# A change to a kernel

A Trainium2 kernel in Tile. Each change is traced through the code before it is run; then its result is given, and at the end why.

## The inputs

From the reference program:

~~~python
D_MODEL = 1024
BATCH = 1
SEQ = 512
DEPTH = 1
ATTN_HEADS = D_MODEL // 256
ATTN_HEAD_DIM = 64
ATTN_V_DIM = 2 * ATTN_HEAD_DIM
ATTN_QK_WIDTH = ATTN_HEADS * 2 * ATTN_HEAD_DIM
ATTN_V_WIDTH = ATTN_HEADS * ATTN_V_DIM
Q_BLOCK = 128
NEG_INF = -1e30
REL_BUCKETS = 32
REL_MAX_DISTANCE = 128
SSM_GROUP_CH = 16
SSM_WIDTH = D_MODEL // 2
SSM_GROUPS = SSM_WIDTH // SSM_GROUP_CH
SSM_STATE = 64
SSM_DT_MIN = 1e-3
SSM_DT_MAX = 1e-1
SSM_EIG_MAX_RE = -1e-4
N_BRANCHES = 2
SPLIT_Q = ATTN_QK_WIDTH
SPLIT_K = SPLIT_Q + ATTN_QK_WIDTH
SPLIT_V = SPLIT_K + ATTN_V_WIDTH
SPLIT_U = SPLIT_V + SSM_WIDTH
IN_WIDTH = SPLIT_U + N_BRANCHES * D_MODEL
MOE_GROUPS = 4
MOE_EXPERTS_PER_GROUP = 8
MOE_EXPERTS = MOE_GROUPS * MOE_EXPERTS_PER_GROUP
MOE_TOP_K = 2
MOE_D_FF = D_MODEL // 2
MOE_BLOCK = 256
NORM_EPS = 1e-6
SUBLN_EPS = 1e-5
kernel_name = 'hybrid_diffattn_s5_hiermoe_block'
~~~

The reference program's inputs, by name, type and shape:

~~~text
x: float32 [1, 512, 1024]
c: float32 [1, 1024]
w_ada: float32 [1, 1024, 6144]
b_ada: float32 [1, 6144]
norm1_g: float32 [1, 1024]
w_in: float32 [1, 1024, 4096]
rel_bias: float32 [32, 4]
lambda_q1: float32 [1, 64]
lambda_k1: float32 [1, 64]
lambda_q2: float32 [1, 64]
lambda_k2: float32 [1, 64]
subln_g: float32 [1, 128]
ssm_lambda_re: float32 [1, 32, 64]
ssm_lambda_im: float32 [1, 32, 64]
ssm_log_step: float32 [1, 32]
ssm_b_re: float32 [1, 32, 64, 16]
ssm_b_im: float32 [1, 32, 64, 16]
ssm_c_re: float32 [1, 32, 16, 64]
ssm_c_im: float32 [1, 32, 16, 64]
ssm_d: float32 [1, 32, 16]
w_glu: float32 [1, 512, 1024]
w_proj_attn: float32 [1, 512, 1024]
w_proj_ssm: float32 [1, 512, 1024]
w_out: float32 [1, 1024, 1024]
norm2_g: float32 [1, 1024]
w_router_group: float32 [1, 1024, 4]
b_router_group: float32 [1, 4]
w_router_expert: float32 [1, 4, 1024, 8]
b_router_expert: float32 [1, 4, 8]
w_expert_in: float32 [1, 32, 1024, 1024]
w_expert_out: float32 [1, 32, 512, 1024]
final_g: float32 [1024]
~~~

## The kernel

This version passes the check below. Parts that the changes do not touch are left out, as marked.

~~~python
import math
from contextlib import ExitStack
import concourse.bass as bass
import concourse.tile as tile
from concourse import mybir
from concourse._compat import with_exitstack
F32 = mybir.dt.float32
F32R = mybir.dt.float32r
BF16 = mybir.dt.bfloat16
I32 = mybir.dt.int32
AF = mybir.ActivationFunctionType
OP = mybir.AluOpType
AX = mybir.AxisListType
PSUM = bass.MemoryType.PSUM
DRAM = bass.MemoryType.DRAM
T, D = 512, 1024
KC = D // 128
NT = T // 128
NE = 32
CAP = 64
H = 4
NST = 16
MAGIC = 12582912.0
TWO_PI = 2.0 * math.pi
# ... lines 25 to 28 left out
LAMBDA_INIT = 0.8 - 0.6 * math.exp(-0.3 * 0)
SUBLN_EPS = 1e-5
LN2_HI = 0.693359375
LN2_LO = math.log(2.0) - LN2_HI
NWS = 4
NWH = 4
RING = 17
FREED = [*range(4, 17), 0, 1, 2, 3]
FA, FB = 3, 3
XG = {0: 0, 1: 1, 3: 2, 5: 3}
GIVE = [(), (), (0, ), (1, ), (2, 3), (4, ), (5, ), (6, 7)]
COL = {"c": 0, "bada": 8, "g1": 24, "subg": 32, "lre": 33, "lim": 49, "ls": 65, "dsk": 81, "ident": 85, "sel": 213}
NCOL = 217
CST = {"iota": 0, "ustr": 512, "tri": 640, "tri4": 704, "i64": 720, "tok": 784, "m32": 792}
NCST = 824
def _ap(t, off, pat):
    a = t[:] if not isinstance(t, bass.AP) else t
    return bass.AP(tensor=a.tensor, offset=a.offset + off, ap=pat)
@with_exitstack
def hybrid_block(ctx: ExitStack, tc: tile.TileContext, x, cols, cst, ada_a, ada_b, b_rows, bc_rows, lamv, relb,
                 onehot, units, rw, rb, bpad, cpad, w_ein, w_eout, out, dbg=None):
    nc = tc.nc
    V, S, G, TE = nc.vector, nc.scalar, nc.gpsimd, nc.tensor
    dbg = dbg or {}
    def dump(name, t):
        if name in dbg:
            nc.sync.dma_start(dbg[name], t)
    per = ctx.enter_context(tc.tile_pool(name="per", bufs=1))
    psum = ctx.enter_context(tc.tile_pool(name="psum", bufs=1, space=PSUM))
    dram = ctx.enter_context(tc.tile_pool(name="dram", bufs=1, space=DRAM))
    def bank(i, shape=(128, 512), name=None):
        return psum.tile(list(shape), F32, tag=f"b{i}", name=name or f"bank{i}")
    p1 = ExitStack()
    late = p1.enter_context(tc.tile_pool(name="late", bufs=1))
    split = p1.enter_context(tc.tile_pool(name="split", bufs=1))
    early = p1.enter_context(tc.tile_pool(name="early", bufs=1))
    mid = p1.enter_context(tc.tile_pool(name="mid", bufs=1))
    def t1(tag, shape, dt=F32, name=None):
        pool = late if tag[:-1] == "tmp" else mid if tag[:-1] in ("BT", "CT", "sgA", "xs") else early
        return pool.tile(list(shape), dt, tag=tag, name=name or tag)
    def tt(o, a, b, op, eng=None):
        return (eng or V).tensor_tensor(o, a, b, op=op)
    def ts(o, a, s1, op0, s2=None, op1=None, eng=None):
        (eng or V).tensor_scalar(o, a, s1, s2, op0=op0, **({"op1": op1} if op1 is not None else {}))
    def stt(o, a, s, b, op0, op1, **k):
        V.scalar_tensor_tensor(o, a, s, b, op0=op0, op1=op1, **k)
    def f32(a):
        return a.bitcast(F32)
    colt = per.tile([128, NCOL], F32, name="colt")
    nc.sync.dma_start(colt, cols)
    xs = [per.tile([128, D], F32, name=f"X{i}", tag=f"X{i}") for i in range(NT)]
    for i in range(NT):
        nc.sync.dma_start(xs[i], x[i * 128:(i + 1) * 128, :])
    cstt = per.tile([128, NCST], F32, name="cstt")
# ... lines 83 to 85 left out
    def col(name, n=1, off=0):
        return colt[:, COL[name] + off:COL[name] + off + n]
    def const(name, v, dt=F32, shape=(128, 1)):
        t = per.tile(list(shape), dt, name=name)
        V.memset(t, v)
        return t
    eps6 = const("eps6", 1e-6)
    halfpi = const("halfpi", math.pi / 2)
    NU = 52
    wu, wst, gate1 = {}, {}, []
    def load(u):
        if u not in wst:
            wst[u] = mid.tile([128, 1024], F32, tag="WS", bufs=NWS, name=f"ws{u}")
            nc.sync.dma_start(wst[u], units[u])
    def unit(u):
# ... lines 101 to 107 left out
        hi = split.tile([128, 1024], F32R, tag="WH", bufs=NWH, name=f"wh{u}")
        lo = split.tile([128, 1024], F32R, tag="WL", bufs=NWH, name=f"wl{u}")
# ... lines 110 to 113 left out
    def ahead(u):
        for v in range(u, min(u + 2, NU)):
            unit(v)
    def blk(b, n=1):
        if b % 8 == 0:
            ahead(b // 8)
        hi, lo = unit(b // 8)[(b % 8) // 4]
        o = 128 * (b % 4)
        return hi[:, o:o + 128 * n], lo[:, o:o + 128 * n]
    def mm3(o, w, xx, start, stop, w_first=True):
        wh, wl = w
        xh, xl = xx
        prs = ((wh, xh), (wh, xl), (wl, xh))
        for i, (a, b) in enumerate(prs):
            if not w_first:
                a, b = b, a
            TE.matmul(o, a, b, start=start and i == 0, stop=stop and i == 2)
    def mm3x(o, st, mv, start, stop):
        (sh, sl), (mh, ml) = st, mv
        for i, (a, b) in enumerate(((sh, mh), (sh, ml), (sl, mh))):
            TE.matmul(o, a, b, start=start and i == 0, stop=stop and i == 2)
    cact = early.tile([128, KC], F32, name="cact")
    S.activation(cact, col("c", 8), AF.Silu)
    c32 = early.tile([128, KC, 32], F32, name="c32")
    V.tensor_copy(c32, cact[:, :, None].to_broadcast([128, KC, 32]))
    def sl(t, i):
        return t[:, i]
    def pair(shape=(128, 2, 512), name="pair"):
        return psum.tile(list(shape), F32, tag="b23", name=name)
    def two(i, name):
        if i == 0:
            return [bank(0, name=name), bank(1, name=name)]
        t = pair(name=name)
        return [t[:, 0], t[:, 1]]
    prm = early.tile([128, 32, NST], F32, name="prm")
    names = ("lr", "st", "mag", "ang", "k", "r", "ar", "sn", "cs", "are", "aim", "fh", "fl", "f4h", "f4l", "den", "nr",
             "cor", "coi", "t0", "t1", "mag4", "c1i", "c2r", "c2i", "c3r", "c3i", "c4r", "c4i")
    P_ = {n: prm[:, i] for i, n in enumerate(names)}
    lre, lim, lst = col("lre", NST), col("lim", NST), col("ls", NST)
    ki = early.tile([128, NST], I32, name="ki")
    def exp_(o, v, k, r):
        ts(r, v, -87.0, OP.max, 88.0, OP.min)
        ts(k, r, 1.0 / math.log(2.0), OP.mult, MAGIC, OP.add)
        ts(k, k, -MAGIC, OP.add)
        stt(r, k, -LN2_HI, r, OP.mult, OP.add)
        stt(r, k, -LN2_LO, r, OP.mult, OP.add)
        ts(o, r, 1.0 / 5040, OP.mult)
        for f in (720, 120, 24, 6, 2, 1):
            stt(o, o, 1.0 / f, r, OP.add, OP.mult)
        ts(ki, k, 127.0, OP.add)
        ts(ki, ki, 23, OP.logical_shift_left)
        stt(o, o, 1.0, ki.bitcast(F32), OP.add, OP.mult)
    def params_a():
        p = P_
        ts(p["lr"], lre, -1e-4, OP.min)
        exp_(p["st"], lst, p["k"], p["t1"])
        tt(p["t0"], p["lr"], p["st"], OP.mult)
        exp_(p["mag"], p["t0"], p["k"], p["t1"])
        tt(p["ang"], lim, p["st"], OP.mult)
# ... lines 173 to 218 left out
    def w32(a, t0, n):
        return a[:, t0:t0 + n, None].to_broadcast([128, n, 32])
    def rsqrt(o, v, tmp):
        ts(o.bitcast(I32), v.bitcast(I32), -0.5, OP.mult, 1597463007.0, OP.add)
        for _ in range(3):
            stt(tmp, o, -0.5, v, OP.mult, OP.mult)
            tt(tmp, tmp, o, OP.mult)
            stt(o, tmp, 1.5, o, OP.add, OP.mult)
    st4 = per.tile([128, 4, NT], F32, name="st4")
# ... lines 228 to 236 left out
    tx = [late.tile([128, 512], F32, tag="mag", bufs=2, name="tx") for i in range(2)]
    BE = [[], []]
    CA = [[t1(f"{a}T{i}", [128, NST // 2, 4, 32], name="CA") for i in range(2)] for a in "BC"]
    G_ = []
    def cmul(o_re, o_im, a_re, a_im, b_re, b_im, tmp):
        tt(o_re, a_re, b_re, OP.mult)
        tt(tmp, a_im, b_im, OP.mult)
        tt(o_re, o_re, tmp, OP.subtract)
        tt(o_im, a_re, b_im, OP.mult)
        tt(tmp, a_im, b_re, OP.mult)
        tt(o_im, o_im, tmp, OP.add)
    def load_bc():
        nc.sync.dma_start(bp, bpad)
    def powers(o, src_, key, m, q, half, tmp):
        t0, n = NST // 2 * half, NST // 2
        a, b = (w32(P_[f"{key}{m}{w}"], t0, n) for w in "ri")
        x_, y_ = (src_[:, ri].rearrange("p (t h) -> p t h", h=32)[:, t0:t0 + n] for ri in range(2))
        cmul(o[0][:, :, q], o[1][:, :, q], a, b, x_, y_, tmp.rearrange("p (t h) -> p t h", h=32)[:, :n])
    def setup_b(half):
        for tg in (("gate2", "xs1"), ("X2", "X3"))[half]:
            pool = mid if tg == "xs1" else per
            BE[half].append(pool.tile([128, NST // 2, 4, 32], F32, tag=tg, name="BE"))
        for q in range(4):
            powers(BE[half], bp, "k", 3 - q, q, half, tx[0])
    def setup_c():
        c0 = per.tile([128, 2, 512], F32, tag="X1", name="c0")
        nc.sync.dma_start(c0, cpad)
        ts(c0[:, 1], c0[:, 1], -1.0, OP.mult)
        return c0
    def setup_g(c0, half):
# ... lines 267 to 275 left out
        gt = late.tile([128, 2, 128], F32, tag="mag", bufs=2, name="gt")
# ... lines 277 to 282 left out
        for c in range(2):
            i = 2 * half + c
            g = per.tile([128, 4, 4, 32], F32, tag=("P0", "rt")[c], name="G") if half else t1(f"v{2 + c}", [128, 4, 4, 32], name="G")
# ... lines 286 to 291 left out
    def bT(a, c):
        return a[:, 4 * c:4 * c + 4][:, :, None].to_broadcast([128, 4, 128])
# ... lines 294 to 309 left out
    hh, hl = (per.tile([128, KC, T], F32R, tag=a, name=a) for a in ("hh", "hl"))
    def hT(k):
        return hh[:, k], hl[:, k]
    ADA_TAGS = [["sgA0", "sgA1", "xs0", "xs1"], [("k0", "k1"), ("k2", "k3"), ("v0", "v1"), ("v2", "v3")],
# ... lines 314 to 339 left out
    gsc = early.tile([128, 4, 2, 2], F32, name="gsc")
    def mod_quarter(cc):
# ... lines 342 to 348 left out
        row = early.tile([128, 128], F32, tag="mrow", name="mrow")
# ... lines 350 to 357 left out
    def xpose_x(k):
        xTp[k] = bank(7, name="xT")
        for i in range(NT):
            TE.transpose(xTp[k][:, i * 128:(i + 1) * 128], xs[i][:, k * 128:(k + 1) * 128], ident)
    def make_h(k):
        g = gsc[:, k // 2, 0, k % 2:k % 2 + 1]
        s_ = gsc[:, k // 2, 1, k % 2:k % 2 + 1]
        hf = late.tile([128, T], F32, tag="hf", bufs=2, name="hf")
        S.activation(hT(k)[0], xTp[k], AF.Identity, scale=g, bias=s_)
        S.activation(hf, xTp[k], AF.Identity, scale=g, bias=s_)
        tt(hT(k)[1], hf, f32(hT(k)[0]), OP.subtract)
    acc = two(0, "acc0") + two(1, "acc2") + [bank(m, name=f"acc{m}") for m in (4, 5)]
    def group0(k):
        for m in range(6):
            mm3(acc[m], blk(6 * k + m), hT(k), k == 0, k == KC - 1)
# ... lines 373 to 385 left out
    setup_b(0)
    table(0)
    setup_b(1)
    uT = []
    for c in range(4):
        t = t1(f"u{c}", [128, T])
        S.copy(t, acc[c])
        uT.append(t)
    qT, kT, vt = [None] * 4, [None] * 4, [None] * 4
    def q_evac(h, ps):
        qT[h] = t1(f"q{h}", [128, T])
        S.activation(qT[h], ps, AF.Copy, scale=0.125)
    q_evac(0, acc[4])
    q_evac(1, acc[5])
    dump("u", uT[0])
    dump("q", qT[0])
    flip = [0]
    def abank(name="acc"):
        flip[0] ^= 1
        return bank(flip[0], name=name)
    def in_chunk(b0):
        ps = abank()
        for k in range(KC):
            mm3(ps, blk(b0 + k), hT(k), k == 0, k == KC - 1)
            tick()
        return ps
    def do_qk(m):
        ps = in_chunk(48 + 8 * m)
        if m < 2:
            q_evac(2 + m, ps)
        else:
            kT[m - 2] = t1(f"k{m - 2}", [128, T], name=f"kT{m - 2}")
            S.copy(kT[m - 2], ps)
    def do_v():
        ps = [bank(b, name="vps") for b in (0, 1, 5, 6)]
        for k in range(KC):
            xh, xl = hT(k)
            vw = blk(96 + 4 * k, 4)
            for i in range(NT):
                tk = slice(i * 128, (i + 1) * 128)
                mm3x(ps[i], (xh[:, tk], xl[:, tk]), vw, k == 0, k == KC - 1)
                tick()
        for i in range(NT):
            vt[i] = t1(f"v{i}", [128, T], name=f"vt{i}")
            S.copy(vt[i], ps[i])
    SGS = ["BT0", "BT1", "CT0", "CT1"]
    SGA = ["sgA0", "sgA1", "xs0", "xs1"]
    thA, thS = [None] * 4, [None] * 4
    def gate_steps(br, m):
        lst_, tg = ((thA, SGA[m // 2]), (thS, SGS[m // 2]))[br]
        ps = abank()
        for k in range(KC):
            mm3(ps, blk(128 + 64 * br + 8 * m + k), hT(k), k == 0, k == KC - 1)
            yield
        if m % 2 == 0:
            lst_[m // 2] = t1(tg, [128, 2, T], name=f"th{br}{m}")
        S.activation(lst_[m // 2][:, m % 2], ps, AF.Tanh, scale=0.5)
    ygh, ygl = [None] * 4, [None] * 4
    U, W, c0 = {}, {}, setup_c()
    def ssm_in(c):
        U[c] = t1(f"v{c % 2}", [128, 4, 128], name="us")
        for j in range(4):
            for q in range(4):
                S.copy(U[c][32 * q:32 * q + 32, j], uT[c][32 * j:32 * j + 32, q::4])
        W[c] = t1("AD0", [128, 2, 4, 128], name="W")
        ps = pair((128, 2, 4, 128), "bt")
        for ri in range(2):
            for j in range(4):
                b = BE[c // 2][ri][:, 4 * (c % 2) + j].rearrange("p q h -> p (q h)")
                TE.transpose(ps[:, ri, j], b, ident)
            S.copy(W[c][:, ri], ps[:, ri])
    def ssm_rotate(c):
        z = per.tile([128, 2, 4, 128], F32, tag="X0", name="z")
        bu = pair((128, 2, 4, 128), "bu")
        for ri in range(2):
            for j in range(4):
                TE.matmul(bu[:, ri, j], W[c][:, ri, j], U[c][:, j], start=True, stop=True)
        m12 = t1("tmp0", [128, 2, 4, 128], name="m12")
        m34 = t1("tmp1", [128, 2, 4, 128], name="m34")
        cs, sn = cosT[c], sinT[c]
        tt(m12[:, 0], bu[:, 0], cs, OP.mult)
        tt(m34[:, 1], bu[:, 0], sn, OP.mult)
        tt(m12[:, 1], bu[:, 1], sn, OP.mult)
        tt(m34[:, 0], bu[:, 1], cs, OP.mult)
        tt(z[:, 0], m12[:, 0], m12[:, 1], OP.add)
        tt(z[:, 1], m34[:, 0], m34[:, 1], OP.subtract)
        return z
    def ssm_scan(c, z):
        mg = late.tile([128, 4, 128], F32, tag="mag", bufs=2, name="mag")
        V.tensor_copy(mg, bT(P_["mag4"], c))
        V.memset(mg[:, :, 0:1], 0.0)
        mgf = mg.rearrange("p j b -> p (j b)")
        for ri in range(2):
            v = z[:, ri].rearrange("p j b -> p (j b)")
            V.tensor_tensor_scan(v, mgf, v, 0.0, op0=OP.mult, op1=OP.add)
    def ssm_back(c, z):
        x_ = t1("xs0", [128, 2, 4, 128], name="xri")
        V.memset(x_[:, :, :, 0:1], 0.0)
        m12 = t1("tmp0", [128, 2, 4, 128], name="m12")
        m34 = t1("tmp1", [128, 2, 4, 128], name="m34")
        cs, sn = cosT[c], sinT[c]
        tt(m12[:, 0], z[:, 0], cs, OP.mult)
        tt(m12[:, 1], z[:, 1], sn, OP.mult)
        tt(m34[:, 0], z[:, 1], cs, OP.mult)
        tt(m34[:, 1], z[:, 0], sn, OP.mult)
        for ri, m, op in ((0, m12, OP.subtract), (1, m34, OP.add)):
            tt(x_[:, ri, :, 1:128], m[:, 0, :, 0:127], m[:, 1, :, 0:127], op)
        return x_
    def ssm_y(c, x_):
        yp = bank(4, (128, 4, 128), "yp")
        for j in range(4):
            for ri in range(2):
                TE.matmul(yp[:, j], CA[c // 2][ri][:, 4 * (c % 2) + j].rearrange("p q h -> p (q h)"), x_[:, ri, j], start=ri == 0,
                          stop=False)
            TE.matmul(yp[:, j], G_[c][:, j].rearrange("p q h -> p (q h)"), U[c][:, j], start=False, stop=True)
        f = late.tile([128, T], F32, tag="hf", bufs=2, name="yf")
        for j in range(4):
            for p in range(4):
                S.activation(f[32 * j:32 * j + 32, p::4], yp[32 * p:32 * p + 32, j], AF.Gelu_apprx_tanh)
        ygh[c] = t1(f"u{c}", [128, T], F32R, name=f"ygh{c}")
        ygl[c] = t1(f"cos{c}", [128, T], F32R, name=f"ygl{c}")
        S.copy(ygh[c], f)
        tt(ygl[c], f, f32(ygh[c]), OP.subtract)
    def ssm_steps():
        z, x_ = None, None
        ssm_in(0)
        for c in range(4):
            z = ssm_rotate(c)
            if c + 1 < 4:
                ssm_in(c + 1)
            yield
            ssm_scan(c, z)
            yield
            if c:
                ssm_y(c - 1, x_)
                bias_load(c - 1)
                yield
            x_ = ssm_back(c, z)
            yield
            if c == 0:
                for p in range(4):
                    for half in range(2):
                        powers(CA[half], c0, "c", p + 1, p, half, tx[1])
                        yield
                for half in range(2):
                    setup_g(c0, half)
                    yield
            if c + 1 < 4:
                table(c + 1)
                yield
        ssm_y(3, x_)
        bias_load(3)
        yield
    mrd = dram.tile([4, D], F32, name="mrd")
    mvb = {}
    AD_TAGS = ["sgA0", "sgA1", "gate2", "X1"]
    def ada_unit(i):
        r, k = i // 8, i % 8
        if k == 0:
            mvb[r] = bank(7, (128, 256), name="mvb")
        tg = AD_TAGS[i % (2 if i < 16 else 4)]
        st = (mid if tg[:3] == "sgA" else per).tile([128, 1024], F32, tag=tg, name="adaw")
        nc.sync.dma_start(st, ada_b[i])
        for j in range(4):
            TE.matmul(mvb[r][32 * j:32 * j + 32], c32[:, k], st[:, 256 * j:256 * j + 256], start=k == 0, stop=k == KC - 1,
                      skip_group_check=True)
        if k == 7:
            mr = early.tile([128, 256], F32, tag="mr", name="mr")
            nc.sync.dma_start(mr, _ap(b_rows, r * D, [[256, 4], [0, 32], [1, 256]]))
            tt(mr, mvb[r], mr, OP.add)
            nc.sync.dma_start(mrd[r:r + 1].rearrange("o (j n) -> (o j) n", j=4), mr[0:128:32])
    oht = mid.tile([33, 640], F32, tag="WS", bufs=NWS, name="oht")
    rbt = early.tile([33, H], F32, name="rbt")
    nc.sync.dma_start(oht, onehot)
    nc.sync.dma_start(rbt, relb)
    lamt = early.tile([128, 4, 64], F32, name="lamt")
    nc.sync.dma_start(lamt, _ap(lamv, 0, [[0, 128], [64, 4], [1, 64]]))
    tv = mid.tile([4, 640], F32, tag="WS", bufs=NWS, name="tv")
    for j in range(2):
        ps = bank(5 + j, (4, 320), "tvp")
        TE.matmul(ps, rbt, oht[:, 320 * j:320 * j + 320], start=True, stop=True)
        S.copy(tv[:, 320 * j:320 * j + 320], ps)
    tvd = dram.tile([4, 640], F32, name="tvd")
    nc.sync.dma_start(tvd, tv)
    bsd = dram.tile([H, 128, T], F32, name="bsd")
    nc.sync.dma_start(bsd, _ap(tvd, 127, [[640, H], [-1, 128], [1, T]]))
    Bt = {}
    def bias_load(h):
        Bt[h] = t1(f"sin{h}", [128, T], name=f"B{h}")
        nc.sync.dma_start(Bt[h], bsd[h])
    lmt = per.tile([128, 8], F32, name="lmt")
    for j in range(2):
        V.tensor_tensor_reduce(lamt[:, 2 * j], lamt[:, 2 * j], lamt[:, 2 * j + 1], 1.0, 0.0, OP.mult, OP.add,
                               lmt[:, j:j + 1])
    S.activation(lmt[:, 2:4], lmt[:, 0:2], AF.Exp)
    stt(lmt[:, 4:5], lmt[:, 2:3], LAMBDA_INIT, lmt[:, 3:4], OP.add, OP.subtract)
    nlam = lmt[:, 5:6]
    ts(nlam, lmt[:, 4:5], -1.0, OP.mult)
    g08 = lmt[:, 6:7]
    ts(g08, col("subg"), 1.0 - LAMBDA_INIT, OP.mult)
    NSTEP, NSSM, NADA = 112,29,84
    steps = ssm_steps()
    done = [0]
    def tick():
        n = done[0]
        done[0] += 1
        if n >= NSTEP:
            return
        if (n + 1) * NSSM // NSTEP > n * NSSM // NSTEP:
            next(steps, None)
        if n < NADA and (n + 1) * 32 // NADA > n * 32 // NADA:
            ada_unit(n * 32 // NADA)
    for m in range(6):
        do_qk(m)
    do_v()
    for m in range(4):
        for _ in gate_steps(0, m):
            tick()
    yah, yal = [None] * 4, [None] * 4
    pps, sms, wTs, pvs, r0s, ofs = {}, {}, {}, {}, {}, {}
    def attn_scores(h, qb):
        if qb == 0:
            r0s[h] = early.tile([128, 5 * NT], F32, tag="r0", bufs=2, name="r0")
        n = 128 * (qb + 1)
        pp = pps[h, qb] = per.tile([128, 2, T], F32, tag=f"X{qb}", name="pp")
        sm = early.tile([128, 8], F32, tag="sm", bufs=4, name="sm")
        ps = two(1, "sc")
        for m in range(2):
            r = slice(64 * m, 64 * m + 64)
            TE.matmul(ps[m][:, :n], qT[h][r, 128 * qb:128 * qb + 128], kT[h][r, :n], start=True, stop=True)
        for m in range(2):
            V.tensor_tensor_reduce(pp[:, m, :n], ps[m][:, :n], Bt[h][:, T - n:], 1.0, -3e38, OP.add, OP.max, sm[:, m:m + 1])
        ts(sm[:, 2:4], sm[:, 0:2], -1.0, OP.mult)
        for m in range(2):
            S.activation(pp[:, m, :n], pp[:, m, :n], AF.Exp, bias=sm[:, 2 + m:3 + m], accum_out=sm[:, 4 + m:5 + m])
        V.reciprocal(sm[:, 6:8], sm[:, 4:6])
        stt(sm[:, 7:8], sm[:, 4:5], sm[:, 7:8], nlam, OP.mult, OP.mult)
        stt(pp[:, 0, :n], pp[:, 1, :n], sm[:, 7:8], pp[:, 0, :n], OP.mult, OP.add)
        sms[h, qb] = sm
    def attn_turn(h, qb):
        tp = bank(7, (128, 4, 128), "wtp")
        for kb in range(qb + 1):
            TE.transpose(tp[:, kb], pps[h, qb][:, 0, 128 * kb:128 * kb + 128], ident)
        wTs[h, qb] = t1(f"tmp{qb % 2}", [128, NT, 128], name="wT")
        S.copy(wTs[h, qb][:, :qb + 1], tp[:, :qb + 1])
    def attn_values(h, qb):
        if qb == 0:
            pvs[h] = bank(4 + h % 2, (128, NT, 128), "pv")
            ofs[h] = late.tile([128, NT, 128], F32, tag="mag", bufs=2, name="of")
        r0 = r0s[h]
        for kb in range(qb + 1):
            TE.matmul(pvs[h][:, qb], wTs[h, qb][:, kb], vt[kb][:, 128 * h:128 * h + 128], start=kb == 0, stop=kb == qb)
        S.activation(ofs[h][:, qb], pvs[h][:, qb], AF.Copy, scale=sms[h, qb][:, 6:7])
        V.tensor_tensor_reduce(scr2, ofs[h][:, qb], ofs[h][:, qb], 1.0, 0.0, OP.mult, OP.add, r0[:, 4 + qb:5 + qb])
    def attn_norm(h):
        r0 = r0s[h]
        ts(r0[:, 4:8], r0[:, 4:8], 1.0 / 128, OP.mult, SUBLN_EPS, OP.add)
        rsqrt(r0[:, 8:12], r0[:, 4:8], r0[:, 12:16])
        for qb in range(NT):
            ts(ofs[h][:, qb], ofs[h][:, qb], r0[:, 8 + qb:9 + qb], OP.mult)
    def attn_out(h):
        tp = bank(6, (128, NT, 128), "otp")
        for qb in range(NT):
            TE.transpose(tp[:, qb], ofs[h][:, qb], ident)
        f = late.tile([128, T], F32, tag="hf", bufs=2, name="of")
        yah[h] = t1(f"q{h}", [128, T], F32R, name=f"yah{h}")
        yal[h] = t1(f"k{h}", [128, T], F32R, name=f"yal{h}")
        tpf = tp.rearrange("p a b -> p (a b)")
        S.activation(yah[h], tpf, AF.Copy, scale=g08)
        ts(f, tpf, g08, OP.mult)
        dump(f"o{h}", f)
        tt(yal[h], f, f32(yah[h]), OP.subtract)
    ysh, ysl = [None] * 4, [None] * 4
    def fill_steps():
        for br, m in [(0, m) for m in range(4, 8)] + [(1, m) for m in range(8)]:
            for _ in gate_steps(br, m):
                yield
        for i in range(4):
            pl, pg = two(i % 2, "plg")
            for o, ps in ((0, pg), (4, pl)):
                for k in range(4):
                    mm3(ps, blk(256 + 8 * i + o + k), (ygh[k], ygl[k]), k == 0, k == 3)
                    yield
                if ps is pg:
                    th = late.tile([128, T], F32, tag="mag", bufs=2, name="thg")
                    S.activation(th, pg, AF.Tanh, scale=0.5)
            f = late.tile([128, T], F32, tag="hf", bufs=2, name="ysf")
            stt(f, th, 1.0, pl, OP.add, OP.mult)
            dump(f"ysf{i}", f)
            ysh[i] = t1(f"v{i}", [128, T], F32R, name=f"ysh{i}")
            ysl[i] = t1(f"sin{i}", [128, T], F32R, name=f"ysl{i}")
            S.copy(ysh[i], f)
            tt(ysl[i], f, f32(ysh[i]), OP.subtract)
    fills = fill_steps()
    def fill(n):
        for _ in range(n):
            next(fills, None)
    scr2 = early.tile([128, 128], F32, name="scr2")
    seq = [(h, qb) for h in range(H) for qb in range(NT)]
    NA = len(seq)
    with tc.manual_schedule(engines={mybir.EngineType.PE}):
        for t in range(NA + 3):
            if 2 <= t < NA + 2:
                attn_values(*seq[t - 2])
                if t % 4 == 1:
                    attn_norm(t // 4 - 1)
            if t < NA:
                attn_scores(*seq[t])
            fill(FA)
            if t == 1:
                for _ in steps:
                    pass
            if 1 <= t < NA + 1:
                attn_turn(*seq[t - 1])
            if t >= 4 and t % 4 == 2:
                attn_out(t // 4 - 1)
            fill(FB)
        for _ in fills:
            pass
    xs = [per.tile([128, D], F32, name=f"x1_{i}", tag=f"X{i}") for i in range(NT)]
    for i in range(NT):
        nc.sync.dma_start(xs[i], x[i * 128:(i + 1) * 128, :])
    gate1.append(t1("tmp0", [128, D], name="gate1"))
    g2s = t1("tmp1", [128, D], name="g2s")
    sh2 = [late.tile([128, T], F32, tag="mag", bufs=2, name=f"sh2{i}") for i in range(2)]
    g2row = mid.tile([128, D], F32, tag="WS", bufs=NWS, name="g2row")
    nc.sync.dma_start(g2row, _ap(bc_rows, 0, [[0, 128], [1, D]]))
    nc.sync.dma_start(gate1[0], _ap(mrd, 0, [[0, 128], [1, D]]))
    for q in range(2):
        nc.sync.dma_start(sh2[q], _ap(mrd, D + T * q, [[0, 128], [1, T]]))
    nc.sync.dma_start(g2s, _ap(mrd, 2 * D, [[0, 128], [1, D]]))
    rows16 = per.tile([16, 128], F32, name="rows16")
    nc.sync.dma_start(rows16[0:8], _ap(mrd, 3 * D, [[128, 8], [1, 128]]))
    nc.sync.dma_start(rows16[8:16], bc_rows[1:2].rearrange("o (j c) -> (o j) c", c=128))
    stt(g2s, g2s, 1.0, g2row, OP.add, OP.mult)
    mh, ml = (per.tile([128, NT, D], F32R, tag=a, name=b) for a, b in (("hh", "mh"), ("hl", "ml")))
    for i in range(4):
        m2s = []
        for m in (2 * i, 2 * i + 1):
            pA, pS = two(m % 2, "pAS")
            for k in range(4):
                mm3(pA, blk(288 + 8 * m + k), (yah[k], yal[k]), k == 0, k == 3)
            for k in range(4):
                mm3(pS, blk(288 + 8 * m + 4 + k), (ysh[k], ysl[k]), k == 0, k == 3)
            a = t1(f"u{m % 2}", [128, T], name="ma")
            b = t1(f"u{2 + m % 2}", [128, T], name="mb")
            m2 = t1(f"cos{m % 4}", [128, T], name="m2")
            stt(a, thA[i][:, m % 2], 1.0, pA, OP.add, OP.mult)
            stt(b, thS[i][:, m % 2], 1.0, pS, OP.add, OP.mult)
            stt(m2, b, 0.5, a, OP.mult, OP.add)
            dump(f"m2_{m}", m2)
            m2s.append(m2)
        for j in range(2):
            cs = slice(256 * i + 128 * j, 256 * i + 128 * j + 128)
            v = m2s[j].rearrange("p (i t) -> p i t", t=128)
            S.activation(mh[:, :, cs], v, AF.Copy, scale=0.5)
            stt(ml[:, :, cs], v, 0.5, f32(mh[:, :, cs]), OP.mult, OP.subtract)
    rwt = late.tile([128, KC, 36], F32, name="rwt")
    nc.sync.dma_start(rwt, rw)
    crow = late.tile([128, 36], F32, name="crow")
    nc.sync.dma_start(crow, _ap(rb, 0, [[0, 128], [1, 36]]))
    ubf = late.tile([128, 128], BF16, name="ubf")
    V.tensor_copy(ubf, cstt[:, CST["ustr"]:CST["ustr"] + 128])
    obf = per.tile([128, 128], BF16, name="obf")
    V.memset(obf, 1.0)
    Msum = [per.tile([128, NE], BF16, name=f"Ms{i}") for i in range(NT)]
    Rm = per.tile([128, NT, NE], F32, name="Rm")
    Cw = per.tile([128, NT, NE], F32, name="Cw")
    cwt = per.tile([128, NT, NE // 2, 6], F32R, name="cwt")
    nx = per.tile([128, NT, 8], F32, name="nx")
    rt, nrt = per.tile([128, 592], F32, tag="rt", name="rt"), [0]
    def part(n, *sh_):
        a = rt[:, nrt[0]:nrt[0] + n]
        nrt[0] += n
        names = "abc"[:len(sh_)]
        return a.rearrange(f"p ({' '.join(names)}) -> p {' '.join(names)}", **dict(zip(names, sh_)))
    La = part(NT * 36, NT, 36)
    rk32 = part(NT * 32, NT, 4, 8)
    oga = part(NT * 4, NT, 4)
    zz = part(8 * NT, 8, NT)
    e4 = part(NT * 4, NT, 4)
    o1, o2 = (part(NT * 32, NT, 32) for _ in range(2))
    Ma = per.tile([128, NT, 4, 8], BF16, name="Ma")
    Ma2 = Ma.rearrange("p t g e -> p t (g e)")
    tri8 = cstt[:, CST["tri"]:CST["tri"] + 64].rearrange("p (i j) -> p i j", j=8)
    tri4 = cstt[:, CST["tri4"]:CST["tri4"] + 16].rearrange("p (i j) -> p i j", j=4)
    h2h, h2l, xg_ = ([None] * NT for _ in range(3))
    def n_(i, j):
        return nx[:, i, j:j + 1]
    def inv_norm(i, s_):
        v, y, t = n_(i, 4), n_(i, 5), n_(i, 6)
        S.activation(t, s_, AF.Sqrt, bias=eps6, scale=1.0 / D)
        ts(v, s_, 1.0 / D, OP.mult, 1e-6, OP.add)
        V.reciprocal(y, t)
        stt(t, y, -0.5, v, OP.mult, OP.mult)
        tt(t, t, y, OP.mult)
        stt(n_(i, 7), t, 1.5, y, OP.add, OP.mult)
        return n_(i, 7)
    def rank_of(rk, v, n, g, tri):
        sh_ = [128, g, n, n]
        d, e = (late.tile(sh_, BF16, tag=f"{a}{n}", name=a) for a in ("gt", "eq"))
# ... lines 787 to 796 left out
    def x1_part(i, c0, n, ps):
# ... lines 798 to 802 left out
        elif c0:
            if i < NT - 1:
                xg_[i] = per.tile([128, D], F32, tag="gate2", name="xg")
# ... lines 806 to 813 left out
    def mtile(k, i):
        ks = slice(128 * k, 128 * k + 128)
        return mh[:, i, ks], ml[:, i, ks]
    turned, nturn, last = {}, [0], []
    def turn(src_, key):
        nturn[0] ^= 1
        tp = bank(7, (128, 4, 128), "h2tp") if nturn[0] else pair((128, 8, 128), "h2tp")
        n = src_.shape[1] // 128
        for k in range(n):
            TE.transpose(tp[:, k], src_[:, 128 * k:128 * k + 128], ident)
        turned[key] = late.tile([128, 4, 128], F32, tag="hf", bufs=2, name="h2T")
        S.copy(turned[key][:, :n], tp[:, :n])
    def logits(lp, key, c0, n, start=True, stop=True):
        for k in range(n // 128):
            TE.matmul(lp, turned[key][:, k], rwt[:, c0 // 128 + k], start=start and k == 0, stop=stop and k == n // 128 - 1,
                      skip_group_check=True)
    P0 = per.tile([128, NT, 2, CAP], F32R, tag="P0", name="P0")
    lp4 = bank(6, (128, NT + 1, 72), "lp4")
    lps = [lp4[:, i, :36] for i in range(NT + 1)]
    def stage_t(i, c0=0, n=T):
        turn(xg_[i][:, c0:c0 + n], (i, c0))
    def stage_l(i, c0=None, n=T):
        L = La[:, i]
# ... lines 837 to 851 left out
        rk4 = late.tile([128, 1, 4], F32, tag="rk4", name="rk4")
# ... lines 853 to 870 left out
    def stage_r(i):
        M = Ma[:, i].rearrange("p g e -> p (g e)")
# ... lines 873 to 886 left out
    def xg_mm(xg, P, i, order=((0, 0), (0, 1), (1, 0), (1, 1))):
        for q, w in order:
            TE.matmul(xg[q], P[:, i].rearrange("p a b -> p (a b)"), (h2h, h2l)[w][i][:, 512 * q:512 * q + 512],
                      start=i == 0 and w == 0, stop=i == NT - 1 and w == 1)
    def weights():
        lg = La[:, :, 0:4]
        def z3(j, n):
            return zz[:, j][:, :, None].to_broadcast([128, NT, n])
# ... lines 895 to 922 left out
    cf = per.tile([128, 1], F32, name="cf")
    ci = per.tile([128, 1], I32, name="ci")
# ... lines 925 to 928 left out
    def stage_x(i):
        xg_mm(xg0, P0, i, ((0, 0), (1, 0), (0, 1), (1, 1)))
# ... lines 931 to 965 left out
    p2 = ctx.enter_context(tc.tile_pool(name="p2", bufs=1, reuse_waits="tile"))
    p2r = ctx.enter_context(tc.tile_pool(name="p2r", bufs=1, reuse_waits="tile"))
    NP = NE // 2
    ring = {}
    nring = [-1]
    def slot(name, n=None, t=F32):
        if n is None:
            n = nring[0] = nring[0] + 1
        return p2r.tile([128, 2, D], t, tag=f"r{FREED[n % RING]}", name=name)
# ... lines 975 to 977 left out
        def rows(p, w, k0, k1):
            for k in range(k0, k1):
                t = slot("w")
                nc.sync.dma_start(t, w[2 * p:2 * p + 2, 128 * k:128 * k + 128].rearrange("e p f -> p e f"))
                ring[p].append(t)
# ... lines 983 to 1004 left out
    def halves(dst, src_):
        n = dst.shape[1] // 2
        last[:] = [e(dst[:, n * j:n * j + n], src_[:, n * j:n * j + n]) for j, e in enumerate((V.tensor_copy, S.copy))]
    def xpose(dst, src_, n, b, fast=False):
        for q in range(0, n, 4):
            tp = bank(b + (q // 4) % 2, (128, 4, 128), "xtp")
            for k in range(4):
                TE.transpose(tp[:, k], src_[:, 128 * (q + k):128 * (q + k) + 128], ident)
            if fast:
                halves(dst[:, q:q + 4], tp)
            else:
                (S.copy if q else V.tensor_copy)(dst[:, q:q + 4], tp)
    def chosen(p):
        if p == 0:
            return P0
        P = p2.tile([128, NT, 2, CAP], F32R, tag="P", name="P")
        tt(P, i64[:, None, None, :].to_broadcast([128, NT, 2, CAP]),
           Rm[:, :, 2 * p:2 * p + 2, None].to_broadcast([128, NT, 2, CAP]), OP.is_equal)
        return P
    def rows_out(xg, fast=False):
        xsb = p2.tile([128, D], F32, tag="xsb", name="xsb")
        for q in range(2):
            if fast:
                halves(xsb[:, 512 * q:512 * q + 512], xg[q])
            else:
                (S.copy if q else V.tensor_copy)(xsb[:, 512 * q:512 * q + 512], xg[q])
        return xsb
    def rows_turn(xsb, fast=False):
        xT = p2.tile([128, KC, 128], F32, tag="xT", name="xT")
        xpose(xT, xsb, KC, 6, fast)
        return xT
    def places(p, P):
# ... lines 1037 to 1039 left out
        ws = p2.tile([128, 8], F32, tag="ws", bufs=3, name="ws")
# ... lines 1041 to 1045 left out
        PT = p2.tile([128, T], F32R, tag="PT", bufs=2, name="PT")
        ts(PT, iota, ws[:, 7:8], OP.is_equal)
        disp[p] = (None, ws, PT)
    def act(hid, a=None):
        if a is None:
            a = p2.tile([128, 512], F32, tag="yf", name="sa")
        S.activation(a, hid[0], AF.Silu)
        tt(a, a, hid[1], OP.mult)
        return a
    def act_turn(a, hT_=None):
        if hT_ is None:
            hT_ = p2.tile([128, 4, 128], F32, tag="hT", name="hT")
        xpose(hT_, a, 4, 7)
        return hT_
    def weigh(p, yb, q, n=512, tiles=None):
        yf, yh, yl = tiles or (p2.tile([128, 512], t, tag=a, name=a)[:, :n]
                               for a, t in (("yf", F32), ("yh", F32R), ("yl", F32R)))
        stt(yf, yb, disp[p][1][:, 6:7], gate2[:, n * q:n * q + n], OP.mult, OP.mult)
        S.copy(yh, yf)
        tt(yl, yf, f32(yh), OP.subtract)
        return yh, yl
    def give(p, y, i, q, b, n=512):
        cs = slice(n * q, n * q + n)
        ps = bank(b, name="cb")[:, :n]
        for w, a in enumerate(y):
            PT = disp[p][2][:, 128 * i:128 * i + 128]
            TE.matmul(ps, PT if len(y) == 2 else f32(PT), a, start=w == 0, stop=w == len(y) - 1)
        tt(xs[i][:, cs], xs[i][:, cs], ps, OP.add)
    def hid_mm(p, hid, xT, k):
        for q in range(2):
            for e in range(2):
                TE.matmul(hid[q][64 * e:64 * e + 64], xT[:, k, 64 * e:64 * e + 64], ring[p][k][:, e, 512 * q:512 * q + 512],
                          start=k == 0, stop=k == KC - 1, skip_group_check=True)
    def yb_mm(p, yb, hT_, f):
        for q in range(2):
            for e in range(2):
                TE.matmul(yb[q][64 * e:64 * e + 64], hT_[:, f, 64 * e:64 * e + 64],
                          ring[p][8 + f][:, e, 512 * q:512 * q + 512], start=f == 0, stop=f == 3,
                          skip_group_check=True)
    def overflow():
        cov = p2.tile([128, NT, NE], F32, tag="P", name="cov")
        ts(cov, Rm, CAP - 1000.0, OP.is_ge)
        tt(cov, cov, Cw, OP.mult)
        covd = dram.tile([NE, 128, NT], F32, name="covd")
        for i in range(NT):
            nc.sync.dma_start(covd[:, :, i].rearrange("e p -> p e"), cov[:, i])
        with tc.For_i(0, NE) as e:
            cv = p2.tile([128, NT], F32, tag="cv", name="cv")
            nc.sync.dma_start(cv, covd[bass.ds(e, 1)].rearrange("e p t -> p (e t)"))
            for i in range(NT):
                xsb = slot("oxs", free[0] + 2)[:, 0]
                tt(xsb, f32(h2h[i]), f32(h2l[i]), OP.add)
                xT = p2.tile([128, KC, 128], F32, tag="xT", name="oxT")
# ... lines 1099 to 1116 left out
                for q in range(2):
                    cs = slice(512 * q, 512 * q + 512)
                    yf = p2.tile([128, 512], F32, tag="yf", name="oyf")
                    stt(yf, yb[q], cv[:, i:i + 1], gate2[:, cs], OP.mult, OP.mult)
                    tt(xs[i][:, cs], xs[i][:, cs], yf, OP.add)
    for i in range(RING):
        p2r.tile([128, 2, D], F32, tag=f"r{i}", name="low")
# ... lines 1124 to 1126 left out
    gate2 = per.tile([128, D], F32, tag="gate2", name="gate2")
    fg = [per.tile([128, 512], F32, tag=a, name="fg") for a in ("P0", "rt")]
    def to_all(dst, r, q):
        ps = bank(6 + q, name="row")
        for j in range(4):
            TE.matmul(ps[:, 128 * j:128 * j + 128], ident[0:16, 8 * r + 4 * q + j:8 * r + 4 * q + j + 1].to_broadcast([16, 128]), rows16,
                      start=True, stop=True, skip_group_check=True)
        S.copy(dst, ps)
    xT = rows_turn(rows_out(xg0, True), True)
    P = P0
    for p in range(NP - 1):
# ... lines 1138 to 1142 left out
        for k in range(KC):
# ... lines 1144 to 1147 left out
            if p == NP - 2 and k in XG:
                if k == 0:
                    P = chosen(p + 1)
# ... lines 1151 to 1155 left out
        if p == 0:
            with tc.issue_after(last[0].ins), tc.issue_after(last[1].ins):
                weights()
                P = chosen(1)
            places(0, P0)
        if p < NP - 2:
            if p:
                P = chosen(p + 1)
# ... lines 1164 to 1214 left out
    def give4(q, i):
        give(NP - 1, ys[q], i, q, 4 + i, 256)
        if q:
            cs = slice(256 * q * (q > 1), 256 * q + 256)
            S.activation(fo[i][:, 1, cs], xs[i][:, cs], AF.Square, accum_out=nx[:, q, i:i + 1])
        if q == 1:
            tt(fo[i][:, 0, :512], xs[i][:, :512], fg[0], OP.mult, eng=G)
# ... lines 1222 to 1246 left out
_INS = []
def _layout(inputs):
# ... lines 1249 to 1251 left out
    L = {}
# ... lines 1253 to 1255 left out
    def colv(v):
        return v.reshape(-1, 128).T
    def states(v):
        return v.reshape(NST, 2, 64).transpose(1, 2, 0).reshape(128, NST)
# ... lines 1260 to 1270 left out
    L["cst"] = np.concatenate([
        np.tile(iot, (128, 1)), np.triu(np.ones((128, 128), f), 1),
        np.tile(np.tril(np.ones((8, 8), f), -1).reshape(1, 64), (128, 1)),
        np.tile(np.tril(np.ones((4, 4), f), -1).reshape(1, 16), (128, 1)), np.tile(iot[:64] - 1000, (128, 1)), tok,
        np.tile(np.eye(32, dtype=f), (4, 1))], 1)
# ... lines 1276 to 1294 left out
    def kblocks(m):
        return [m[:, :, 128 * j:128 * j + 128].transpose(0, 1, 2) for j in range(m.shape[2] // 128)]
# ... lines 1297 to 1301 left out
    def bym(mat):
        for m in range(mat.shape[2] // 128):
            for kc in range(mat.shape[0]):
                blocks.append(mat[kc, :, 128 * m:128 * m + 128])
# ... lines 1306 to 1344 left out
def kernel(**inputs):
    import numpy as np
    import concourse.bacc as bacc
    from concourse.bass_utils import run_bass_kernel_spmd
    arrays = _layout(inputs)
    nc = bacc.Bacc("TRN2", target_bir_lowering=False, num_devices=1, dynamic_dma_scratch_size=1024)
    args = [nc.dram_tensor(k, a.shape, mybir.dt.from_np(a.dtype), kind="ExternalInput").ap() for k, a in arrays.items()]
    o = nc.dram_tensor("out", (T, D), F32, kind="ExternalOutput").ap()
    with tile.TileContext(nc, schedule_with_timeline_sim=True) as tc:
        hybrid_block(tc, *args, o)
    r = run_bass_kernel_spmd(nc, [arrays], core_ids=[0])
    return r.results[0]["out"].reshape(1, T, D)
~~~

## The check

Each version is built for the chip and then run in the instruction-level simulator with its race detector on. The run must end, and the outputs must be finite and agree with the reference within bounds. A version can fail by a data race, a semaphore race, a deadlock, NaN or inf, wrong values, a read of memory that it has not written, or a refusal by the build. The simulator fills memory that was never written with NaN and refuses most reads of bytes that still belong to an earlier tile. Tile gives a tile its slot at its first write; tiles of one tag take their slots in the order in which the code first writes them, while other ready work may be reordered; a deadlock over slots is found when the kernel is built.

## Change 1, to the kernel above

~~~diff
--- before.py
+++ after.py
@@ -583,7 +583,7 @@
     ts(nlam, lmt[:, 4:5], -1.0, OP.mult)
     g08 = lmt[:, 6:7]
     ts(g08, col("subg"), 1.0 - LAMBDA_INIT, OP.mult)
-    NSTEP, NSSM, NADA = 112,29,84
+    NSTEP, NSSM, NADA = 112,29,100
     steps = ssm_steps()
     done = [0]
     def tick():
~~~

### Trace

1. The diff has one hunk, in `NSTEP, NSSM, NADA = 112,29,84`: NADA becomes 100. Only `tick()` uses it, to space the 32 calls of `ada_unit`. Those calls touch tags sgA0, sgA1, gate2 and X1 (`AD_TAGS`), bank 7 (`mvb`), tag `mr` and DRAM `mrd`. No shape, operand or engine changes.

2. Number of ticks. `do_qk` runs 6 chunks of 8 ticks: n = 0..47. `do_v` runs 8 × 4: n = 48..79. The loop over `gate_steps(0, m)` for m = 0..3 gives 4 × 8: n = 80..111. The total is 112, equal to NSTEP. Unit i is called where (n+1)·32//100 steps up, so at n = ceil((i+1)·100/32) − 1.
 - First trips: i=0 at n=3, i=1 at n=6.
 - Middle: i=16 at ceil(53.125)−1 = 53.
 - Last: i=27 at 87, i=28 at 90, i=29 at 93, i=30 at 96, i=31 at 99.
 
 All 32 are issued, since 99 < 112. Are any mrd rows lost? No: i=31 has k=7, so row 3 is still written in code before `rows16` reads it.

3. Does the later start of units harm gate2 or X1? For i ≥ 16 the tag is `AD_TAGS[i % 4]`. The first gate2 unit is i=18, at n=59 (with 84 it was n=49). The first X1 unit is i=19, at n=62 (before, n=52). The earlier holders are BE[0]'s gate2 tile, read by `ssm_in(0)`, `ssm_in(1)` and `setup_g`, and `c0` in X1, read by `powers` and `setup_g`. NSSM is unchanged, so the units only move later relative to those readers in the code. The last X1 unit, i=31 at n=99, precedes the attention loop's `pp` tiles under X{qb}, first written after n=111. This closes.

4. Does the move matter for sgA0 and sgA1? In `gate_steps`, the line `lst_[m // 2] = t1(tg, [128, 2, T], name=f"th{br}{m}")` takes `SGA[m // 2]`: sgA0 for m=0,1 and sgA1 for m=2,3. `t1` sends the prefix "sgA" to pool `mid`, and `ada_unit` also uses `mid` for `tg[:3] == "sgA"`. The pool has bufs=1 and no bufs override is given, so both share a single slot per tag, 4096 bytes a partition.

5. Order of first writes in sgA0. For m=0 the eight yields are followed by ticks n = 80..87; after n=87 the generator resumes and `th00` is written by the Tanh activation. With NADA = 84 the last unit falls at n=83, ahead of that. With 100, i=28 comes at n=90, and 28 % 4 = 0 selects sgA0. So the sequence on the tag is i=24, `th00`, then i=28. For sgA1, i=29 comes at n=93 and `th02` is created after n=103, so that tag keeps the safe order.

6. When is `th00` released? It is `thA[0]`. Its second half is written by gate m=1 after n=95, and both halves are read by `stt(a, thA[i][:, m % 2], 1.0, pA, OP.add, OP.mult)` with i=0, after the whole attention block. The slot cannot pass to unit 28 until that read is finished.

7. Can that read happen without unit 28? `pA` comes from `mm3(pA, blk(288 + 8 * m + k), (yah[k], yal[k]), ...)`. `yah` is made in `attn_out` from `ofs`, from `pvs`, from `wTs`, which `attn_turn` copies out of `tp = bank(7, (128, 4, 128), "wtp")`. Bank 7, tag b7 with bufs=1, is held by `mvb[3]`, created at i=24. It is read by `tt(mr, mvb[r], mr, OP.add)` at i=31, after the accumulation of i=24..31, unit 28 included. The first `wtp` is written later in code than `mvb[3]`, so it needs that bank's release.

8. The circle: DMA of unit 28 → needs release of `th00` → needs `pA` → needs `yah` → needs `wtp` in bank 7 → needs release of `mvb[3]` → needs the matmuls of unit 28 → needs its DMA. Could reordering let unit 28 take sgA0 before `th00`? No: first writes of one tag follow the code. Could other slots serve? `mid` has bufs=1 for this tag and b7 is one slot.

9. Remaining places: `mr` (tag, bufs=1) and `mrd` rows are used in the same order as before. Bank 7's use by `xpose_x` lies earlier in code. Nothing further arises.

10. The deciding fault holds on every schedule: a slot cycle through sgA0 and bank 7, which the slot allocation meets while the kernel is built, before any value is computed. The forecast is a deadlock reported at build time.

Verdict before the run: it deadlocks (chance of passing: 3 in 100).

### Result

The version deadlocked.

~~~text
DeadlockException: Deadlock detected!
Tile th02_1926 (needed by I-2041, InstActivation from kernel.py::442) is waiting for a slot of tag 'sgA1' of pool 'mid' (bufs=1); all of that tag's slots are held by adaw_1843.
Tile adaw_1815 (needed by I-1816, InstDMACopy from kernel.py::548) is waiting for a slot of tag 'sgA0' of pool 'mid' (bufs=1); all of that tag's slots are held by th00_1787.
Tile acc_2059 (needed by I-2066, InstMatmult from kernel.py::130) is waiting for a slot of tag 'b1' of pool 'psum' (bufs=1); all of that tag's slots are held by acc_1856.
Tile wh24_2242 (needed by I-2244, InstActivation from kernel.py::110) is waiting for a slot of tag 'WH' of pool 'split' (bufs=4); all of that tag's slots are held by wh20_1931, wh21_2062, wh22_2108, wh23_2167.
Tile ws28_2532 (needed by I-2533, InstDMACopy from kernel.py::99) is waiting for a slot of tag 'WS' of pool 'mid' (bufs=4); all of that tag's slots are held by ws24_2240, ws25_2313, ws26_2384, ws27_2458.
If the tiles on a line above must be live at the same time, raise bufs= for their tag or give some of them another tag.
  line 1353, in kernel: with tile.TileContext(nc, schedule_with_timeline_sim=True) as tc:
~~~

## Trying a fix

Steps 5 to 8 found this fault. The message's adaw_1815, waiting for sgA0 behind th00_1787, is unit 28; th02_1926 waits behind adaw_1843, unit 29. Units from 28 on must avoid both th tags. Alternating gate2 and X1 supplies that while NADA stays 100; each earlier holder there is released by its matmuls.

~~~diff
--- before.py
+++ after.py
@@ -544,5 +544,5 @@
         if k == 0:
             mvb[r] = bank(7, (128, 256), name="mvb")
-        tg = AD_TAGS[i % (2 if i < 16 else 4)]
+        tg = AD_TAGS[2 + i % 2 if i >= 28 else i % (2 if i < 16 else 4)]
         st = (mid if tg[:3] == "sgA" else per).tile([128, 1024], F32, tag=tg, name="adaw")
         nc.sync.dma_start(st, ada_b[i])
~~~

Units 28 and 30 take gate2 behind unit 26, and 29 and 31 take X1 behind unit 27, so no weight load waits for th00 and mvb[3] can finish. The last sgA units become 24 and 25, called at n=78 and n=81, before th00 and th02. Space is unchanged, since both tags already hold such tiles. The remaining risk is a second ordering fault around X1 and the attention tiles, but those are first written after n=111. Chance of passing: 94 in 100.

The patched version passed the check.

The run confirms that with NADA still at 100 the build orders all units and the check passes; the patched version was not run on a chip. The patch cures the fault for the check. Unit 30 now follows unit 28 in gate2, and unit 31 follows unit 29 in X1. "units from 28 on must avoid both th tags" is too strong: unit 29, at n=93, precedes `th02`, and units 30 and 31 already had gate2 and X1. Moving unit 29 was not tested alone.

## Why change 1 failed

The check states the rule that decides the case: tiles of one tag are first written in code order. The single slot is `bufs=1` of pool `mid`. Before the change NADA=84 put unit 28 at n=76 and the last unit at n=83, so every unit on sgA0 or sgA1 came in the code ahead of `th00`, which follows tick 87.

On a chip. The build stops while the instructions are being ordered, so no program exists and nothing reaches a chip.

The trace in hindsight. Steps 5 to 8 decided the case and hold, as do the tick totals (48, 32, 32) and the unit positions 3, 6, 53, 87, 90, 93, 96 and 99.

Step 5's remark that sgA1 "keeps the safe order" is right about code order, yet the message shows that tag blocked too, as a consequence: likely unit 29 cannot finish behind unit 28, since both accumulate into `mvb[3]`. The trace did not foresee this side line. The message also names no wait on b7, the bank of steps 7 and 8: the build stopped with acc_2059 waiting for b1 behind acc_1856. The bank 7 part of the circle is therefore read from the code and not shown by the run.

The first run settles that the allocator does not give unit 28 the slot before `th00`, and the patched version shows that gate2 and X1 can take the late units at the new spacing. No deciding step rested on left-out lines; step 3's reader `setup_g` and step 9's calls of `xpose_x` are partly in them.

To carry over. When a change moves the point at which interleaved work is issued, recompute where its last pieces fall against the first write of any long-lived tile sharing a tag whose slots can all be held, here a single one, then check whether that tile's last reader depends on those pieces.
